# A change to a kernel

A Trainium2 kernel in raw Bass. Each change is traced through the code before it is run; then its result is given, and at the end why.

## The inputs

From the reference program:

~~~python
D_MODEL = 1024
BATCH = 1
SEQ = 512
DEPTH = 2
N_MIXERS = 2
CHUNK = 64
RMS_EPS = 1e-6
RWKV_HEAD = 64
RWKV_HEADS = D_MODEL // RWKV_HEAD
DECAY_LORA = max(32, int(round(1.8 * D_MODEL ** 0.5 / 32)) * 32)
A_LORA = max(32, int(round(1.8 * D_MODEL ** 0.5 / 32)) * 32)
GATE_LORA = max(32, int(round(0.6 * D_MODEL ** 0.8 / 32)) * 32)
GN_EPS = 64e-5
N_SHIFT_MIX = 6
SGU_BLOCK = 128
D_SGU = D_MODEL
SGU_GROUPS = 8
SGU_GROUP_DIM = D_SGU // SGU_GROUPS
LN_EPS = 1e-5
D_FF = -(-8 * D_MODEL // (3 * 256)) * 256
N_A = (DEPTH + 1) // N_MIXERS + (0 if N_MIXERS == 2 else 0)
N_B = DEPTH // N_MIXERS
DEPTH_2 = 1
D_MIX = D_MODEL
MLA_HEADS = 4
MLA_NOPE = 128
MLA_ROPE = 64
MLA_QK = MLA_NOPE + MLA_ROPE
MLA_V = 128
MLA_Q_LORA = 384
MLA_KV_LORA = 256
DIFF_HEADS = 4
DIFF_DQK = 64
DIFF_DV = 2 * DIFF_DQK
IN_MLA = MLA_Q_LORA + MLA_KV_LORA + MLA_ROPE
IN_DIFF_Q = DIFF_HEADS * 2 * DIFF_DQK
IN_DIFF_V = DIFF_HEADS * DIFF_DV
IN_COLS = IN_MLA + 2 * IN_DIFF_Q + IN_DIFF_V
def setup_inputs(seed=0):
    out = dict(first_inputs(seed))
    for name, value in second_inputs(seed + 1).items():
        if name != "x":
            out[name + "_2"] = value
    return out
def setup_inputs(seed=0):
    import zlib
    import numpy as np
    out = dict(_drawn_inputs(seed))
    spreads = {}
    factors = {'rwkv_w1': 2.992,
     'rwkv_w2': 2.965,
     'rwkv_gn_b': 2.947,
     'sgu_b_in': 4.106,
     'sgu_ln_b': 7.747,
     'ada_b_2': 8.0,
     'norm1_g_2': 8.0,
     'mla_q_lat_g_2': 8.0,
     'mla_w_q_up_2': 8.0,
     'mla_kv_lat_g_2': 8.0,
     'mla_w_kv_up_2': 5.291,
     'mla_q_g_2': 8.0,
     'mla_k_g_2': 8.0,
     'diff_q_g_2': 8.0,
     'diff_k_g_2': 8.0,
     'diff_lq1_2': 64.0,
     'diff_lk1_2': 64.0,
     'diff_lq2_2': 8.0,
     'diff_lk2_2': 8.0,
     'diff_subln_g_2': 8.0,
     'norm2_g_2': 8.0,
     'peer_w_q_2': 5.805,
     'peer_sub_keys_2': 5.794,
     'peer_u_2': 6.44,
     'peer_v_2': 5.791}
    for name, (base, spread) in spreads.items():
        noise = np.random.default_rng([zlib.crc32(name.encode()), seed]).standard_normal(out[name].shape)
        drawn = base * np.exp(spread * noise) if base else spread * noise
        out[name] = __import__('jax').numpy.asarray(drawn.astype(out[name].dtype))
    for name, factor in factors.items():
        out[name] = (out[name] * factor).astype(out[name].dtype)
    return out
~~~

## The kernel

This version passes the check below. Parts that the changes do not touch are left out, as marked.

~~~python
from contextlib import ExitStack
import numpy as np
import concourse.bass as bass
from concourse import mybir
F32 = mybir.dt.float32
R32 = mybir.dt.float32r
U8 = mybir.dt.uint8
U32 = mybir.dt.uint32
BF16 = mybir.dt.bfloat16
ALU = mybir.AluOpType
ACT = mybir.ActivationFunctionType
AX = mybir.AxisListType
T = 512
D = 1024
NT = T // 128
KD = D // 128
BASE = 16512
KB = 1024
AT_X, AT_RAW, AT_SPLIT, AT_PHASE, AT_CONST = 0, 16, 32, 56, 194
# ... lines 20 to 29 left out
        self.queue, self.at = queue, at
# ... lines 31 to 42 left out
class Queue:
# ... lines 44 to 52 left out
        before = self.done
        self.done = tok = Tok(self, len(self.items))
        self.items.append((fn, args, kw, waits, None))
        self.before = before
        return tok
    def dma(self, fn, out, in_, dsem, w=None):
        self(fn, out, in_, w=w)
        self.items[-1] = self.items[-1][:4] + (dsem.sem,)
        self.done = self.before
        dsem.value += 16
        return Landed(dsem.sem, dsem.value)
    def last(self):
        return self.done
# ... lines 66 to 70 left out
    def flush(self, eng):
        seen = {}
        for i, (fn, args, kw, waits, dsem) in enumerate(self.items):
            need = {}
            for t in waits:
                sem, value = (t.queue.sem, t.queue.rank[t.at]) if isinstance(t, Tok) else (t.sem, t.value)
# ... lines 77 to 87 left out
class Place:
    def __init__(self, ap, dsem=None):
        self.ap, self.dsem, self.busy, self.last = ap, dsem, False, []
    @property
    def free(self):
        return self.last
    @free.setter
    def free(self, toks):
        self.last, self.busy = toks, False
class Turns:
    def __init__(self, places):
        self.places, self.n = places, 0
    def get(self):
        p = self.places[self.n % len(self.places)]
        self.n += 1
        assert not p.busy
        p.busy = True
        return p
def program(nc, I, out, ctx, first="rwkv", last="peer"):
    def sem(name):
        return ctx.enter_context(nc.semaphore(name))
    M, SP = Queue(sem("s_pe")), Queue(sem("s_sp"))
    S, V, G = (Queue(sem(n), chained=True) for n in ("s_act", "s_dve", "s_pool"))
    pe, act, dve, pool, sp = nc.tensor, nc.scalar, nc.vector, nc.gpsimd, nc.sync
    def place(name, kb, shape, dt=F32):
        return nc.alloc_sbuf_tensor_at(name, shape, dt, offset=BASE + kb * KB)
    X = place("x_rows", AT_X, [128, 4, D])[:, :, :]
    raws = Turns([Place(place(f"raw{i}", AT_RAW + 4 * i, [128, 1024])[:, :], DmaSem(sem(f"s_w{i}")))
# ... lines 116 to 119 left out
    def f(kb, cols):
        if (kb, cols) not in views:
            views[kb, cols] = place(f"f{kb}_{cols}", AT_PHASE + kb, [128, cols])
        return views[kb, cols][:, :]
    def fF(kb, k=8):
        return f(kb, k * 512).rearrange("p (k t) -> p k t", k=k)
    def fT(kb):
        return f(kb, 4 * D).rearrange("p (t d) -> p t d", t=4)
    def pair(name, kb, k):
        return [place(f"{name}_{n}", AT_PHASE + kb + 2 * k * h, [128, k, 512], R32)[:, :, :]
                for h, n in enumerate("hl")]
    psum = Turns([Place(ctx.enter_context(nc.psum_tensor(f"bank{i}", [128, 512], F32))[:, :]) for i in range(8)])
# ... lines 132 to 137 left out
    ident = sb("ident", [128, 128])
# ... lines 139 to 142 left out
    gb0 = sb("gb0", [128, D])
    gb1 = sb("gb1", [128, D])
    small = sb("small", [128, 416])
# ... lines 146 to 150 left out
    s_m = DmaSem(sem("s_m"))
# ... lines 152 to 167 left out
    for v, vec in enumerate((VEC1, VEC2)):
        at = 0
# ... lines 170 to 178 left out
        b.free = [vec_ready]
    vec_ready = V(dve.tensor_copy, masks[:, :, :].rearrange("p a b -> p (a b)"), extra[:, 256:1536], w=c_all)
    extra_free = vec_ready
    def vec(name, k):
        v, at = stacks[name]
        return (vec1, vec2)[v][:, at + k:at + k + 1]
    def bcol(dst, vector, dsem, w):
        return SP.dma(sp.dma_start, dst, vector.partition_broadcast(128), dsem, w=w)
    turn = [0]
    def evac(out_, in_, w, scale=None):
        turn[0] += 1
        if turn[0] % 2:
            if scale is None:
                return S(act.copy, out_, in_, w=w)
            return S(act.activation, out_, in_, ACT.Copy, scale=scale, w=w)
        if scale is None:
            return V(dve.tensor_copy, out_, in_, w=w)
        return V(dve.tensor_scalar, out_, in_, scale, None, ALU.mult, w=w)
# ... lines 197 to 199 left out
    def plan(W, rows, n0, n1, split=True):
        groups = []
        for g0 in range(n0, n1, 512):
            gw = min(512, n1 - g0)
            per, k, group = 1024 // gw, 0, []
            while k < len(rows):
                kn = 1
                while kn < per and k + kn < len(rows) and rows[k][1] == 128 and rows[k + kn][1] == 128:
                    kn += 1
                group.append(len(chunks))
                chunks.append((W, rows, k, kn, g0, gw, split))
                k += kn
            groups.append((g0, gw, group))
        plans.append((rows, groups, split))
    def fetch():
        W, rows, k, kn, g0, gw, split = chunks[len(staged)]
        slot = raws.get()
        r0, rn = rows[k]
        dst = slot.ap[0:rn, 0:kn * gw].rearrange("p (k n) -> p k n", k=kn)
        src = W[r0:r0 + kn * rn, g0:g0 + gw].rearrange("(k p) n -> p k n", k=kn)
        here = SP.dma(sp.dma_start, dst, src, slot.dsem, w=slot.free)
        if not split:
            staged.append((dst, None, here, slot))
            return
        two = splits.get()
        hi, lo = [x[0:rn, 0:kn * gw].rearrange("p (k n) -> p k n", k=kn) for x in two.ap]
        th = S(act.copy, hi, dst, w=[here, two.free])
        tl = V(dve.tensor_tensor, lo, dst, hi.bitcast(F32), ALU.subtract, w=[th, here, two.free])
        slot.free = [th, tl]
        staged.append((hi, lo, [th, tl], two))
    def chunk(i):
# ... lines 231 to 237 stand in the diff
        nk = len(rows)
        n0 = groups[0][0]
        reads = {}
        for g0, gw, group in groups:
            cols = [(j, min(128, gw - j)) for j in range(0, gw, 128)] if kind == "F" else \
                [(j, 128) for j in range(0, 512, 128)]
            banks = [psum.get() for _ in cols]
            for c in group:
                hi, lo, here, slot = chunk(c)
                _, _, k0, kn, *_ = chunks[c]
                for k in range(k0, k0 + kn):
                    x = operand(k)
                    parts = [(hi, x[0]), (hi, x[1]), (lo, x[0])] if split else [(hi, x)]
                    toks = []
                    for (j, m), b in zip(cols, banks):
                        for n, (a, y) in enumerate(parts):
                            w = [here, deps(k), b.free if k == 0 else None]
                            fl = dict(start=k == 0 and n == 0, stop=k == nk - 1 and n == len(parts) - 1, w=w)
                            if kind == "F":
                                t = M(pe.matmul, b.ap[0:m, :], a[:, k - k0, j:j + m], y, **fl)
                            else:
                                t = M(pe.matmul, b.ap[:, 0:gw], y[:, j:j + 128], a[:, k - k0, :], **fl)
# ... lines 260 to 265 stand in the diff
                else:
                    b.free = flat(take(j // 128, g0, gw, b.ap[:, 0:gw], t))
            for _ in range(2):
                if later:
                    later.pop(0)()
        return reads
    def two_parts(src, parts, k, w, eng=None):
        th = S(act.copy, parts[0][:, k, :], src, w=w)
        return [th, V(dve.tensor_tensor, parts[1][:, k, :], src, parts[0][:, k, :].bitcast(F32), ALU.subtract,
                      w=[w, th])]
    def rows_of(n):
        return [(r, min(128, n - r)) for r in range(0, n, 128)]
    def rstd(cols, n, eps, w, view=None):
        c = small[:, cols] if view is None else view
        t = V(dve.tensor_scalar, c, c, 1.0 / n, eps, ALU.mult, ALU.add, w=w)
        t = S(act.sqrt, c, c, w=t)
        return V(dve.reciprocal, c, c, w=t)
    def rms_rows(src, n, junk, at, w):
        for tt in range(NT):
            t = S(act.activation, junk, src(tt), ACT.Square, accum_out=small[:, at + tt:at + tt + 1],
                  w=[w(tt) if callable(w) else w, ])
        return rstd(slice(at, at + NT), n, 1e-6, t)
    def to_fm(src, nft, dst, gain, w, take=None):
        out_ = []
        for ft in range(nft):
            b = psum.get()
            for tt in range(NT):
                t = M(pe.transpose, b.ap[:, tt * 128:(tt + 1) * 128], src(tt, ft), ident[:, :],
                      w=[b.free if tt == 0 else None, w(tt) if callable(w) else w])
            if take is not None:
                e = take(ft, b.ap, t)
            else:
                e = evac(dst(ft), b.ap, t, scale=gain(ft) if gain else None)
            b.free = flat(e)
            out_.append(e)
        return out_
    def split_take(dst, gain, shift=None, tmp=None, w=None):
        tw = [Place(x) for x in tmp] if tmp else None
        def take(ft, b, t):
            g = gain(ft) if gain else 1.0
            if shift is None:
                th = S(act.activation, dst[0][:, ft, :], b, ACT.Copy, scale=g, w=[t, w])
                return [th, V(dve.scalar_tensor_tensor, dst[1][:, ft, :], b, g, dst[0][:, ft, :].bitcast(F32),
                              ALU.mult, ALU.subtract, w=[t, th])]
            p = tw[ft % 2]
            e = V(dve.tensor_scalar, p.ap, b, g, shift(ft), ALU.mult, ALU.add, w=[t, p.free])
            p.free = two_parts(p.ap, dst, ft, [e, w])
            split_take.done[ft] = p.free
# ... lines 314 to 316 left out
    def norm_rows(x, tmp, w):
# ... lines 318 to 320 left out
    def norm_fm(x, tmp, dst, gain, w, shift=None, temps=None):
# ... lines 322 to 325 left out
    gb = {"free0": None, "free1": None}
# ... lines 327 to 330 left out
        for tt in range(NT):
# ... lines 332 to 341 left out
    def ffn(i, x_done):
# ... lines 343 to 346 left out
        hd = norm_fm(X, rows, h, lambda ft: vec(f"ng{i}2", ft), x_done)
        tmp = Turns([Place(f(120 + 2 * q, 512)) for q in range(8)])
        for p in tmp.places:
            p.free = [M.last()]
        ready, at = {}, {}
# ... lines 352 to 367 left out
        last = [ready[j] for j in range(nf)]
# ... lines 369 to 374 left out
    def rwkv_plan():
        W = I["rwkv_w_rkv"][0]
# ... lines 377 to 387 left out
    def rwkv(x_done):
        h, xx = fF(0), fF(16)
        xs = pair("mixed", 32, 8)
        r_, k_, ta, lw = fF(64), fF(80), fF(96), fF(112)
        v_ = fT(112)
# ... lines 393 to 395 left out
        hd = to_fm(lambda tt, ft: rows[:, tt, ft * 128:(ft + 1) * 128], KD, lambda ft: h[:, ft, :],
# ... lines 397 to 421 left out
        rt, kt, vt, wt, at, gt = {}, {}, {}, {}, {}, {}
# ... lines 423 to 429 left out
        def lora(i, width, mid):
# ... lines 431 to 436 left out
            md = {}
# ... lines 438 to 505 left out
        later.extend([lambda k=k: keys(k) for k in range(KD)])
# ... lines 507 to 514 left out
        md = lora(3, 64, ACT.Tanh)
        expand(64, md, fin_w)
        md = lora(4, 64, ACT.Copy)
# ... lines 518 to 520 left out
        md = lora(5, 160, ACT.Sigmoid)
# ... lines 522 to 560 left out
        free = [None, None]
# ... lines 562 to 565 left out
        for ch in range(4):
            cs = slice(ch * 128, (ch + 1) * 128)
            turn_bk(ch)
            for gp in range(2):
# ... lines 570 to 593 left out
                def turned(u, src, dst, w):
                    B, hv, hs = units[u]
                    b = psum.get()
                    for i in range(2):
                        t = M(pe.transpose, b.ap[:, i * 128:(i + 1) * 128], B[src][:, 2 * hv + i, :], ident[:, :],
                              w=[at_[u][src], b.free])
                    b.free = at_[u][dst] = S(act.copy, B[dst][:, hs, :], halves(b), w=[t, w])
# ... lines 601 to 663 left out
                if ch < 3:
                    b = psum.get()
                    for i, pf in enumerate(pairs):
# ... lines 667 to 672 left out
                        if ch:
                            t = M(pe.matmul, b.ap[:, o], ident[:, :], ST[:, pf, :], start=False, stop=True,
                                  skip_group_check=True)
                    bb = b.ap.rearrange("p (h x) -> p h x", h=4)
                    es = []
                    for q in range(2):
                        pr = slice(64 * q, 64 * q + 64)
# ... lines 680 to 693 left out
                def n1(steps=steps):
# ... lines 695 to 704 left out
                def n3(steps=steps, gc=gc, vo=vo, bo=bo, used=ufree):
# ... lines 706 to 708 left out
                    e2 = G(pool.tensor_tensor, v8, v8, bo, ALU.mult, w=[used, bonus_t])
# ... lines 710 to 739 left out
    def sgu(x_done):
# ... lines 741 to 743 left out
        hd = norm_fm(X, o, h, lambda ft: vec("ng10", ft), x_done)
# ... lines 745 to 756 left out
        for half in range(2):
# ... lines 758 to 772 left out
        bl = bcol(bb0, I["sgu_b_in"][0, D:2 * D], DmaSem(sem("s_bb")), start)
# ... lines 774 to 784 left out
        for tt in range(NT):
            e0 = V(dve.bn_stats, st[:, tt, 0:6], v[:, tt, 0:512], w=vd[tt, 0])
            e1 = V(dve.bn_stats, st[:, tt, 6:12], v[:, tt, 512:1024], w=vd[tt, 512])
# ... lines 788 to 792 left out
        for tt in range(NT):
# ... lines 794 to 799 left out
        for g in range(8):
            b = psum.get()
            for tt in range(NT):
                oc = b.ap[:, tt * 128:(tt + 1) * 128]
                M(pe.matmul, oc, one, bsr[:, g * 128:(g + 1) * 128], start=True, stop=False, w=[b.free, l0, o1],
                  skip_group_check=True)
# ... lines 806 to 810 left out
        od = [[] for _ in range(NT)]
        def take_o(tt, n0, n, b, t):
            e = evac(o[:, tt, n0:n0 + n], b, t)
            od[tt].append(e)
            return e
        gemm("T", lambda k: (us2[0][:, k, :], us2[1][:, k, :]), take_o, lambda k: us[k])
        return post_add(o, f(0, D), lambda tt: [od[tt], M.last()], I["norm_gains"][1, 1], x_done)
    mod = small[:, 256:304]
    def ada_plan():
        for g in range(12):
            plan(I["ada_w_2"][0], rows_of(D), g * 512, g * 512 + 512, split=False)
    def ada_units():
        sc = small[:, 240:248]
        _, at = stacks["c"]
        e0 = S(act.activation, sc, vec2[:, at:at + 8], ACT.Silu, w=vec_ready)
        _, ab = stacks["adab"]
        ends = []
        def piece(g):
            b = psum.get()
            _, groups, _ = plans[taken[0]]
            taken[0] += 1
            for c in groups[0][2]:
                w_, _, here, slot = chunk(c)
                _, _, k0, kn, *_ = chunks[c]
                for k in range(kn):
                    for j in range(4):
                        first_one = k0 + k + j == 0
                        t = M(pe.matmul, b.ap[:, j:j + 1], w_[:, k, j * 128:(j + 1) * 128],
                              sc[:, k0 + k:k0 + k + 1], start=first_one, stop=k0 + k == 7, w=[here, e0, b.free],
                              skip_group_check=True)
                slot.free = [t]
            e = V(dve.tensor_tensor, mod[:, 4 * g:4 * g + 4], b.ap[:, 0:4], vec2[:, ab + 4 * g:ab + 4 * g + 4],
                  ALU.add, w=t)
            b.free = [e]
            ends.append(e)
            if g == 11:
                for at_, col, name in ((304, 8, "n1"), (312, 32, "n2")):
                    a = stacks[name][1]
                    ends.append(V(dve.scalar_tensor_tensor, small[:, at_:at_ + 8], mod[:, col:col + 8], 1.0,
                                  vec2[:, a:a + 8], ALU.add, ALU.mult, w=ends))
        return [lambda g=g: piece(g) for g in range(12)], ends
    def gate_rows(dst, col, w):
        out_ = []
        for hf in range(2):
            b = psum.get()
            for i in range(4):
                k = hf * 4 + i
                t = M(pe.matmul, b.ap[:, i * 128:(i + 1) * 128], mod[:, col + k:col + k + 1].to_broadcast([128, 128]),
                      ident[:, :], start=True, stop=True, w=[w, b.free])
            e = V(dve.tensor_copy, dst[:, hf * 512:(hf + 1) * 512], b.ap, w=t)
            b.free = [e]
# ... lines 862 to 868 stand in the diff
    def attn(x_done, md):
        hF = pair("attnh", 0, 8)
        x2 = [x_done, md]
        hd = norm_fm(X, fT(32), hF, lambda ft: small[:, 304 + ft:305 + ft], x2, shift=lambda ft: mod[:, ft:ft + 1],
                     temps=[f(134, 512), f(136, 512)])
# ... lines 874 to 886 stand in the diff
        gq, gk, gm, gmk = (tl[:, 256 + 64 * i:320 + 64 * i] for i in range(4))
        lam = tl[:, 512:768]
        ls = tl[:, 768:776]
        SP.dma(sp.dma_start, cosr, I["k_cos"].rearrange("(t p) n -> p t n", p=128), s_m, w=start)
        SP.dma(sp.dma_start, sinr, I["k_sin"].rearrange("(t p) n -> p t n", p=128), s_m, w=start)
        for dst, src in ((gq, I["diff_q_g_2"][0]), (gk, I["diff_k_g_2"][0]), (gm, I["mla_q_g_2"][0, 128:192]),
                         (gmk, I["mla_k_g_2"][0, 128:192]), (lam[:, 0:64], I["diff_lq1_2"][0]),
# ... lines 894 to 912 stand in the diff
        ln = []
        for tt in range(NT):
# ... lines 915 to 920 stand in the diff
                   split_take(l3, lambda ft: vec("qlat", ft), w=pj_end))
        kd = to_fm(lambda tt, ft: pj[:, tt, 384 + ft * 128:384 + (ft + 1) * 128], 2, None, None,
                   lambda tt: ln[tt], split_take(l2, lambda ft: vec("kvlat", ft), w=pj_end))
        qt_ = f(71, 4 * 768).rearrange("p (t n) -> p t n", t=4)
        kv = fT(87)
        td = [[] for _ in range(NT)]
        def take_q(tt, n0, n, b, t):
            e = evac(qt_[:, tt, n0:n0 + n], b, [t, start])
            td[tt].append(e)
            return e
        def take_kv(tt, n0, n, b, t):
            e = evac(kv[:, tt, n0:n0 + n], b, [t, start])
            td[tt].append(e)
# ... lines 934 to 1098 stand in the diff
            e = V(dve.tensor_tensor, tmp[:, tt, n0:n0 + n], b, gb0[:, n0:n0 + n], ALU.mult, w=[t, g1, fence])
            xn[tt].append(V(dve.tensor_tensor, X[:, tt, n0:n0 + n], X[:, tt, n0:n0 + n], tmp[:, tt, n0:n0 + n],
                            ALU.add, w=[e, x_done]))
            return e
        gemm("T", lambda k: (mF[0][:, k, :], mF[1][:, k, :]), take_x, lambda k: mt[k])
        gb["free0"] = xn[-1]
        return [t for x in xn for t in x]
    def peer_plan():
        plan(I["peer_w_q_2"][0], rows_of(D), 0, 2048)
    def peer(x_done, md):
        hF = pair("peerh", 0, 8)
        hd = norm_fm(X, fT(32), hF, lambda ft: small[:, 312 + ft:313 + ft], [x_done, md],
                     shift=lambda ft: mod[:, 24 + ft:25 + ft], temps=[f(134, 512), f(136, 512)])
        start = [M.last(), hd, x_done]
        g2 = gate_rows(gb1[:, :], 40, [md, gb["free1"]])
        qF = fF(32, 16)
        kn_ = f(64, 2048).rearrange("p (s d) -> p s d", s=16)
        kT = f(72, 2048).rearrange("p (s n) -> p s n", s=16)
        kl = SP.dma(sp.dma_start, kn_, I["peer_sub_keys_2"][0].rearrange("h s n d -> n (h s) d"), s_m, w=start)
        kd = []
        for g in range(4):
            b = psum.get()
            for i in range(4):
                t = M(pe.transpose, b.ap[:, i * 128:(i + 1) * 128], kn_[:, g * 4 + i, :], ident[:, :],
                      w=[kl, b.free])
            e = evac(kT[:, g * 4:g * 4 + 4, :], b.ap.rearrange("p (a b) -> p a b", a=4), t)
# ... lines 1125 to 1127 left out
        def take_q(j, m, b, t):
            qd[j] = evac(qF[:, j, :], b, [t, start])
            return qd[j]
        gemm("F", lambda k: (hF[0][:, k, :], hF[1][:, k, :]), take_q, lambda k: hd[k])
# ... lines 1132 to 1142 left out
        fa, fb = take(128), take(128)
# ... lines 1144 to 1147 left out
        iot = gb0[:, 0:128]
        iob = gb0[:, 0:16]
        trs = [gb0[:, 144 + i * 128:272 + i * 128] for i in range(3)]
# ... lines 1151 to 1162 left out
        Eu = Turns([Place(place(f"eu{q}", AT_RAW + 4 * q, [128, 1024])[:, :], DmaSem(sem(f"s_eu{q}")))
# ... lines 1164 to 1166 left out
        Eg = Turns([Place(place(f"eg{q}", AT_RAW + 28 + 2 * q, [128, 512])[:, :], DmaSem(sem(f"s_eg{q}")))
# ... lines 1168 to 1172 left out
        def turn_rows(u, ul, tb):
            es = []
            for hf in range(2):
# ... lines 1176 to 1182 left out
                e2 = V(dve.tensor_tensor, tb.ap[1][:, hs], b.ap, tb.ap[0][:, hs].bitcast(F32), ALU.subtract,
# ... lines 1184 to 1199 left out
        def early_load(j):
            u = Eu.get()
            early[j] = [u, SP.dma(sp.dma_start, u.ap, Ud[:, j, :], u.dsem, w=u.free)]
        def early_turn(j):
            tb = Et.get()
            early[j] = [tb, turn_rows(*early[j], tb)]
        def early_unit(j):
# ... lines 1207 to 1212 left out
            g.free = [G.dma(pool.dma_start, Ad[j], g.ap, g.dsem, w=e)]
# ... lines 1214 to 1225 left out
        for tt in range(NT):
# ... lines 1227 to 1253 left out
            for h in range(8):
                ch = cand[:, h * 256:(h + 1) * 256]
                c3 = ch.rearrange("p (a b) -> p a b", a=16)
                b_ = V(dve.tensor_tensor, c3, s4[:, h, 0, :].unsqueeze(2).to_broadcast([128, 16, 16]),
# ... lines 1258 to 1260 left out
                b_ = V(dve.max, m0, ch, w=b_)
                b_ = V(dve.max_index, i0, m0, ch, w=b_)
                b_ = V(dve.match_replace, ch, m0, ch, -3.0e38, w=b_)
                b_ = V(dve.max, m1, ch, w=b_)
# ... lines 1265 to 1269 left out
            x1 = V(dve.tensor_single_scalar, au, fpu, 4, ALU.logical_shift_right, w=fr[-1])
            x2 = V(dve.tensor_single_scalar, bu, fpu, 15, ALU.bitwise_and, w=fr[-1])
            x1 = V(dve.tensor_copy, fa, au, w=x1)
# ... lines 1273 to 1275 left out
            for src, half, dst, xw in ((fa, 0, ii, x1), (fb, 1, jj, x2)):
                s3 = src.rearrange("p (h k) -> p h k", h=8)
                for h in range(8):
                    c3 = cand[:, h * 256:(h + 1) * 256].rearrange("p (k a) -> p k a", k=16)
                    e1 = V(dve.tensor_tensor, c3, s3[:, h, :].unsqueeze(2).to_broadcast([128, 16, 16]),
                           iob.unsqueeze(1).to_broadcast([128, 16, 16]), ALU.is_equal, w=[e, xw, it])
                    e1 = V(dve.tensor_tensor, c3, c3, f4[:, h, half, :].unsqueeze(1).to_broadcast([128, 16, 16]),
# ... lines 1283 to 1328 left out
        fence = [written, awritten, M.last(), V.last(), S.last(), G.last(), start]
        NG = 64
        def slots(kb, n, name, cols):
            return Turns([Place(f(kb + q * cols // 256, cols), DmaSem(sem(f"{name}{q}"))) for q in range(n)])
# ... lines 1333 to 1362 left out
        def loads(g):
# ... lines 1364 to 1369 left out
            for x in range(2):
                if 2 * g < NEARLY:
                    u = gl.get()
                    us.append((u, SP.dma(sp.dma_start, u.ap, Ad[2 * g + x], u.dsem, w=u.free)))
                else:
                    u = Ub.get()
                    us.append((u, SP.dma(sp.dma_start, u.ap, Ud[:, 2 * g + x, :], u.dsem, w=u.free)))
                v = Vb.get()
                vl = SP.dma(sp.dma_start, v.ap, Vd[:, 2 * g + x, :], v.dsem, w=v.free)
# ... lines 1379 to 1417 left out
        for tt in range(NT):
# ... lines 1419 to 1427 left out
    md = "attn" in run or "peer" in run
# ... lines 1429 to 1437 left out
        core_work, md = ada_units()
# ... lines 1439 to 1453 left out
    SP(sp.nop, w=od)
# ... lines 1455 to 1506 left out
~~~

## The check

Each version is built for the chip and then run in the instruction-level simulator with its race detector on. The run must end, and the outputs must be finite and agree with the reference within bounds. A version can fail by a data race, a semaphore race, a deadlock, NaN or inf, wrong values, a read of memory that it has not written, or a refusal by the build. The simulator fills memory that was never written with NaN and refuses most reads of bytes that still belong to an earlier tile.

## Change 1, to the kernel above

~~~diff
--- before.py
+++ after.py
@@ -231,7 +231,7 @@
         while len(staged) < min(i + 1 + AHEAD, len(chunks)):
             fetch()
         return staged[i]
-    later = []
+    later, beside = [], []
     def gemm(kind, operand, take, deps):
         rows, groups, split = plans[taken[0]]
         taken[0] += 1
@@ -260,6 +260,8 @@
                         toks.append(t)
                     reads[k] = t
                 slot.free = [t]
+                if beside:
+                    beside.pop(0)()
             for (j, m), b, t in zip(cols, banks, toks):
                 if kind == "F":
                     b.free = flat(take((g0 - n0 + j) // 128, m, b.ap[0:m, :], t))
@@ -862,7 +864,8 @@
             out_.append(e)
         return out_
     def attn_plan():
-        plan(I["w_in_2"][0], rows_of(D), 0, 2240)
+        for n0, n1 in ((512, 1536), (0, 512), (1536, 2048), (2048, 2240)):
+            plan(I["w_in_2"][0], rows_of(D), n0, n1)
         plan(I["mla_w_q_up_2"][0], rows_of(384), 0, 768)
         plan(I["mla_w_kv_up_2"][0], rows_of(256), 0, 1024)
         plan(I["w_out_2"][0], rows_of(D), 0, D)
@@ -874,13 +877,6 @@
         start = M.last()
         pj = f(32, 4 * 2240).rearrange("p (t n) -> p t n", t=4)
         pd = [[] for _ in range(NT)]
-        def take_p(tt, n0, n, b, t):
-            e = evac(pj[:, tt, n0:n0 + n], b, [t, start])
-            pd[tt].append(e)
-            return e
-        gemm("T", lambda k: (hF[0][:, k, :], hF[1][:, k, :]), take_p, lambda k: hd[k])
-        pj_end = M.last()
-        lat2 = pair("lats", 0, 5)
         tl = f(67, 1024)
         cosr = tl[:, 0:128].rearrange("p (t n) -> p t n", t=4)
         sinr = tl[:, 128:256].rearrange("p (t n) -> p t n", t=4)
@@ -894,19 +890,46 @@
                          (lam[:, 64:128], I["diff_lk1_2"][0]), (lam[:, 128:192], I["diff_lq2_2"][0]),
                          (lam[:, 192:256], I["diff_lk2_2"][0])):
             ml = SP.dma(sp.dma_start, dst, src.partition_broadcast(128), s_m, w=start)
-        e = V(dve.tensor_tensor, lam[:, 0:64], lam[:, 0:64], lam[:, 64:128], ALU.mult, w=ml)
-        e2 = V(dve.tensor_tensor, lam[:, 128:192], lam[:, 128:192], lam[:, 192:256], ALU.mult, w=ml)
-        e = V(dve.reduce_sum, ls[:, 0:1], lam[:, 0:64], AX.X, w=e)
-        e2 = V(dve.reduce_sum, ls[:, 1:2], lam[:, 128:192], AX.X, w=e2)
-        e = S(act.activation, ls[:, 0:2], ls[:, 0:2], ACT.Exp, w=[e, e2])
-        e = V(dve.tensor_tensor, ls[:, 2:3], ls[:, 1:2], ls[:, 0:1], ALU.subtract, w=e)
-        lam_t = V(dve.tensor_scalar, ls[:, 2:3], ls[:, 2:3], -0.2, None, ALU.add, w=e)
-        wk = f(119, 4096)
-        junk = wk[:, 0:1024]
+        wk, wm = f(119, 4096), f(103, 4096)
         rs = small[:, 320:416].rearrange("p (t n) -> p t n", t=4)
+        rd = small[:, 0:64].rearrange("p (t n) -> p t n", t=4)
+        def take_p(tt, n0, n, b, t):
+            e = evac(pj[:, tt, n0:n0 + n], b, [t, start])
+            pd[tt].append(e)
+            return e
+        def in_proj():
+            return gemm("T", lambda k: (hF[0][:, k, :], hF[1][:, k, :]), take_p, lambda k: hd[k])
+        def bc(v_, n, m):
+            return v_.unsqueeze(2).to_broadcast([128, n, m])
+        def rope(v_, n, tt, r_, g_, tmp, w):
+            e = V(dve.tensor_tensor, v_, v_, bc(r_, n, 64), ALU.mult, w=w)
+            e = V(dve.tensor_tensor, v_, v_, g_.unsqueeze(1).to_broadcast([128, n, 64]), ALU.mult, w=[e, ml])
+            c1 = cosr[:, tt].unsqueeze(1).to_broadcast([128, n, 32])
+            s1 = sinr[:, tt].unsqueeze(1).to_broadcast([128, n, 32])
+            ta, tb = (tmp[:, 256 * i:256 * i + n * 32].rearrange("p (s n) -> p s n", s=n) for i in range(2))
+            x1, x2_ = v_[:, :, 0:32], v_[:, :, 32:64]
+            pa = V(dve.tensor_tensor, ta, x2_, s1, ALU.mult, w=e)
+            pb = V(dve.tensor_tensor, tb, x1, s1, ALU.mult, w=e)
+            pc = V(dve.tensor_tensor, x1, x1, c1, ALU.mult, w=pb)
+            pd_ = V(dve.tensor_tensor, x2_, x2_, c1, ALU.mult, w=pa)
+            return [V(dve.tensor_tensor, x1, x1, ta, ALU.subtract, w=pc),
+                    V(dve.tensor_tensor, x2_, x2_, tb, ALU.add, w=pd_)]
+        roped = {}
+        def rope_diff(tt, half):
+            v_ = pj[:, tt, 704 + 512 * half:1216 + 512 * half].rearrange("p (s n) -> p s n", s=8)
+            jd = wk[:, 512 * half:512 * half + 512].rearrange("p (s n) -> p s n", s=8)
+            r_ = rd[:, tt, 8 * half:8 * half + 8]
+            e = S(act.activation, jd, v_, ACT.Square, w=[pd[tt], start])
+            e = V(dve.tensor_reduce, r_, jd, AX.X, ALU.add, w=e)
+            e = rstd(None, 64, 1e-6, e, view=r_)
+            roped[tt, half] = rope(v_, 8, tt, r_, (gq, gk)[half], wk[:, 1024:1536], e)
+        in_proj()
+        beside.extend([lambda tt=tt: rope_diff(tt, 0) for tt in range(NT)])
+        in_proj()
+        junk = wm[:, 0:1024]
         for tt in range(NT):
-            e = S(act.activation, junk[:, 0:384], pj[:, tt, 0:384], ACT.Square, accum_out=rs[:, tt, 0:1],
-                  w=[pd[tt], start])
+            S(act.activation, junk[:, 0:384], pj[:, tt, 0:384], ACT.Square, accum_out=rs[:, tt, 0:1],
+              w=[pd[tt], start])
             e2 = S(act.activation, junk[:, 384:640], pj[:, tt, 384:640], ACT.Square, accum_out=rs[:, tt, 1:2], w=None)
         e = rstd(None, 384, 1e-6, e2, view=rs[:, :, 0])
         e2 = rstd(None, 256, 1e-6, e2, view=rs[:, :, 1])
@@ -915,6 +938,11 @@
             a = V(dve.tensor_scalar, pj[:, tt, 0:384], pj[:, tt, 0:384], rs[:, tt, 0:1], None, ALU.mult, w=[e, e2])
             a2 = V(dve.tensor_scalar, pj[:, tt, 384:640], pj[:, tt, 384:640], rs[:, tt, 1:2], None, ALU.mult, w=e2)
             ln.append([a, a2])
+        in_proj()
+        beside.extend([lambda tt=tt: rope_diff(tt, 1) for tt in range(NT)])
+        in_proj()
+        pj_end = M.last()
+        lat2 = pair("lats", 0, 5)
         l3 = [x[:, 0:3, :] for x in lat2]
         l2 = [x[:, 3:5, :] for x in lat2]
         qd = to_fm(lambda tt, ft: pj[:, tt, ft * 128:(ft + 1) * 128], 3, None, None, lambda tt: [ln[tt], start],
@@ -934,165 +962,181 @@
             return e
         gemm("T", lambda k: (l3[0][:, k, :], l3[1][:, k, :]), take_q, lambda k: qd[k])
         gemm("T", lambda k: (l2[0][:, k, :], l2[1][:, k, :]), take_kv, lambda k: kd[k])
-        rd = small[:, 0:64].rearrange("p (t n) -> p t n", t=4)
-        fin = []
-        for tt in range(NT):
-            q4 = qt_[:, tt, :].rearrange("p (h n) -> p h n", h=4)
-            k4 = kv[:, tt, :].rearrange("p (h n) -> p h n", h=4)
-            jq = junk[:, 0:768].rearrange("p (h n) -> p h n", h=4)
-            jk = wk[:, 768:1792].rearrange("p (h n) -> p h n", h=4)
-            jd = wk[:, 1792:2816 + 64]
-            e = S(act.activation, jq, q4, ACT.Square, w=[td[tt], fin])
-            e1 = S(act.activation, jk, k4, ACT.Square, w=None)
-            e2 = S(act.activation, jd, pj[:, tt, 640:1728], ACT.Square, w=None)
-            r0 = V(dve.tensor_reduce, rs[:, tt, 0:4], jq[:, :, 0:128], AX.X, ALU.add, w=[e, ln])
-            r1 = V(dve.tensor_reduce, rs[:, tt, 4:8], jq[:, :, 128:192], AX.X, ALU.add, w=e)
-            r2 = V(dve.tensor_reduce, rs[:, tt, 8:12], jk[:, :, 0:128], AX.X, ALU.add, w=e1)
-            r3 = V(dve.tensor_reduce, rs[:, tt, 12:13], jd[:, 0:64], AX.X, ALU.add, w=e2)
-            r4 = V(dve.tensor_reduce, rd[:, tt, :], jd[:, 64:1088].rearrange("p (s n) -> p s n", s=16), AX.X,
-                   ALU.add, w=e2)
-            a = rstd(None, 128, 1e-6, [r0], view=rs[:, tt, 0:4])
-            b_ = rstd(None, 64, 1e-6, [r1], view=rs[:, tt, 4:8])
-            c_ = rstd(None, 128, 1e-6, [r2], view=rs[:, tt, 8:12])
-            d_ = rstd(None, 64, 1e-6, [r3], view=rs[:, tt, 12:13])
-            f_ = rstd(None, 64, 1e-6, [r4], view=rd[:, tt, :])
-            def bc(v_, n, m):
-                return v_.unsqueeze(2).to_broadcast([128, n, m])
-            m = [V(dve.tensor_tensor, q4[:, :, 0:128], q4[:, :, 0:128], bc(rs[:, tt, 0:4], 4, 128), ALU.mult, w=a),
-                 V(dve.tensor_tensor, k4[:, :, 0:128], k4[:, :, 0:128], bc(rs[:, tt, 8:12], 4, 128), ALU.mult, w=c_)]
-            d16 = pj[:, tt, 704:1728].rearrange("p (s n) -> p s n", s=16)
-            kp = pj[:, tt, 640:704].rearrange("p (s n) -> p s n", s=1)
-            segs = [(q4[:, :, 128:192], 4, rs[:, tt, 4:8], gm, b_), (kp, 1, rs[:, tt, 12:13], gmk, d_),
-                    (d16[:, 0:8], 8, rd[:, tt, 0:8], gq, f_), (d16[:, 8:16], 8, rd[:, tt, 8:16], gk, f_)]
-            for v_, n, r_, g_, wt_ in segs:
-                e = V(dve.tensor_tensor, v_, v_, bc(r_, n, 64), ALU.mult, w=wt_)
-                e = V(dve.tensor_tensor, v_, v_, g_.unsqueeze(1).to_broadcast([128, n, 64]), ALU.mult, w=[e, ml])
-                c1 = cosr[:, tt].unsqueeze(1).to_broadcast([128, n, 32])
-                s1 = sinr[:, tt].unsqueeze(1).to_broadcast([128, n, 32])
-                ta = wk[:, 2880:2880 + n * 32].rearrange("p (s n) -> p s n", s=n)
-                tb = wk[:, 3136:3136 + n * 32].rearrange("p (s n) -> p s n", s=n)
-                tc = wk[:, 3392:3392 + n * 32].rearrange("p (s n) -> p s n", s=n)
-                x1, x2_ = v_[:, :, 0:32], v_[:, :, 32:64]
-                pa = V(dve.tensor_tensor, ta, x2_, s1, ALU.mult, w=[e, fin])
-                pb = V(dve.tensor_tensor, tb, x1, s1, ALU.mult, w=e)
-                pc = V(dve.tensor_tensor, x1, x1, c1, ALU.mult, w=pb)
-                pd_ = V(dve.tensor_tensor, x2_, x2_, c1, ALU.mult, w=pa)
-                fa = V(dve.tensor_tensor, x1, x1, ta, ALU.subtract, w=pc)
-                fb = V(dve.tensor_tensor, x2_, x2_, tb, ALU.add, w=pd_)
-                fin = [fa, fb]
-                m += fin
-            fin = m + [e2]
+        while beside:
+            beside.pop(0)()
+        lat = M.last()
+        e = V(dve.tensor_tensor, lam[:, 0:64], lam[:, 0:64], lam[:, 64:128], ALU.mult, w=ml)
+        e2 = V(dve.tensor_tensor, lam[:, 128:192], lam[:, 128:192], lam[:, 192:256], ALU.mult, w=ml)
+        e = V(dve.reduce_sum, ls[:, 0:1], lam[:, 0:64], AX.X, w=e)
+        e2 = V(dve.reduce_sum, ls[:, 1:2], lam[:, 128:192], AX.X, w=e2)
+        e = S(act.activation, ls[:, 0:2], ls[:, 0:2], ACT.Exp, w=[e, e2])
+        e = V(dve.tensor_tensor, ls[:, 2:3], ls[:, 1:2], ls[:, 0:1], ALU.subtract, w=e)
+        lam_t = V(dve.tensor_scalar, ls[:, 2:3], ls[:, 2:3], -0.2, None, ALU.add, w=e)
+        dqk = fF(119)
+        roped_all = list(roped.values())
+        dd = to_fm(lambda tt, ft: pj[:, tt, 704 + ft * 128:832 + ft * 128], 8, lambda ft: dqk[:, ft, :], None,
+                   roped_all)
+        negm = f(26, 128)
+        nm = SP.dma(sp.dma_start, negm, I["k_negm"], s_m, w=lat)
         qn, kn_ = fF(103, 4), fF(111, 4)
         qp = fF(16, 4)
         kpe = f(24, 512)
-        dqk = fF(119)
-        lat = M.last()
-        d1 = to_fm(lambda tt, ft: qt_[:, tt, ft * 192:ft * 192 + 128], 4, lambda ft: qn[:, ft, :],
-                   lambda ft: vec("qg", 0), [fin, lat])
-        d2 = to_fm(lambda tt, ft: kv[:, tt, ft * 256:ft * 256 + 128], 4, lambda ft: kn_[:, ft, :],
-                   lambda ft: vec("kg", 0), fin)
-        d3 = to_fm(lambda tt, ft: pj[:, tt, 704 + ft * 128:832 + ft * 128], 8, lambda ft: dqk[:, ft, :], None, fin)
-        d4 = []
-        for hh in range(5):
-            b = psum.get()
-            for tt in range(NT):
-                src = qt_[:, tt, hh * 192 + 128:hh * 192 + 192] if hh < 4 else pj[:, tt, 640:704]
-                t = M(pe.transpose, b.ap[0:64, tt * 128:(tt + 1) * 128], src, ident[:, :], w=[fin, b.free])
-            e = evac((qp[0:64, hh, :] if hh < 4 else kpe[0:64, :]), b.ap[0:64, :], t)
-            b.free = [e]
-            d4.append(e)
-        ready = [d1, d2, d3, d4]
-        cmt = M.last()
-        negm = f(26, 128)
-        nm = SP.dma(sp.dma_start, negm, I["k_negm"], s_m, w=lat)
         mixed_ = fT(0)
-        ptm = [f(71 + 2 * i, 512) for i in range(8)]
-        pp = Turns([Place(ptm[i]) for i in range(4)])
-        pt = Turns([Place(ptm[4 + i]) for i in range(3)])
+        mla = []
+        normed = []
+        def norm_mla(tt):
+            q4 = qt_[:, tt, :].rearrange("p (h n) -> p h n", h=4)
+            k4 = kv[:, tt, :].rearrange("p (h n) -> p h n", h=4)
+            kp = pj[:, tt, 640:704].rearrange("p (s n) -> p s n", s=1)
+            jq = wm[:, 0:768].rearrange("p (h n) -> p h n", h=4)
+            jk = wm[:, 768:1280].rearrange("p (h n) -> p h n", h=4)
+            jp = wm[:, 1280:1344]
+            e = S(act.activation, jq, q4, ACT.Square, w=[td[tt], normed[-1:]])
+            e1 = S(act.activation, jk, k4[:, :, 0:128], ACT.Square, w=None)
+            e2 = S(act.activation, jp, pj[:, tt, 640:704], ACT.Square, accum_out=rs[:, tt, 12:13], w=None)
+            r0 = V(dve.tensor_reduce, rs[:, tt, 0:4], jq[:, :, 0:128], AX.X, ALU.add, w=[e, ln])
+            r1 = V(dve.tensor_reduce, rs[:, tt, 4:8], jq[:, :, 128:192], AX.X, ALU.add, w=e)
+            r2 = V(dve.tensor_reduce, rs[:, tt, 8:12], jk, AX.X, ALU.add, w=e1)
+            h1 = V(dve.tensor_scalar, rs[:, tt, 0:4], rs[:, tt, 0:4], 0.5, None, ALU.mult, w=[r0, r1, r2])
+            h2 = V(dve.tensor_scalar, rs[:, tt, 8:12], rs[:, tt, 8:12], 0.5, None, ALU.mult, w=h1)
+            a = rstd(None, 64, 1e-6, [h1, h2, e2], view=rs[:, tt, 0:13])
+            m = [V(dve.tensor_tensor, q4[:, :, 0:128], q4[:, :, 0:128], bc(rs[:, tt, 0:4], 4, 128), ALU.mult, w=a),
+                 V(dve.tensor_tensor, k4[:, :, 0:128], k4[:, :, 0:128], bc(rs[:, tt, 8:12], 4, 128), ALU.mult, w=a)]
+            m += rope(q4[:, :, 128:192], 4, tt, rs[:, tt, 4:8], gm, wm[:, 1536:2048], a)
+            m += rope(kp, 1, tt, rs[:, tt, 12:13], gmk, wm[:, 2048:2560], a)
+            normed.append([m, e2])
+        def turn_mla():
+            c1 = to_fm(lambda tt, ft: qt_[:, tt, ft * 192:ft * 192 + 128], 4, lambda ft: qn[:, ft, :],
+                       lambda ft: vec("qg", 0), [normed, lat])
+            c2 = to_fm(lambda tt, ft: kv[:, tt, ft * 256:ft * 256 + 128], 4, lambda ft: kn_[:, ft, :],
+                       lambda ft: vec("kg", 0), [normed])
+            mla.extend([c1, c2])
+            for hh in range(5):
+                b = psum.get()
+                for tt in range(NT):
+                    src = qt_[:, tt, hh * 192 + 128:hh * 192 + 192] if hh < 4 else pj[:, tt, 640:704]
+                    t = M(pe.transpose, b.ap[0:64, tt * 128:(tt + 1) * 128], src, ident[:, :],
+                          w=[normed, lat, b.free])
+                e = evac((qp[0:64, hh, :] if hh < 4 else kpe[0:64, :]), b.ap[0:64, :], t)
+                b.free = [e]
+                mla.append(e)
+        gf = [gb["free0"], gb["free1"]]
+        ptm = [f(83, 512), f(85, 512), f(28, 512), f(30, 512), gb0[:, 0:512], gb0[:, 512:1024]]
+        pp = Turns([Place(x) for x in ptm])
+        pt = Turns([Place(x) for x in (f(135, 512), gb1[:, 0:512], gb1[:, 512:1024])])
         for p in pp.places + pt.places:
-            p.free = [cmt]
-        col = [0]
+            p.free = [lat, gf]
         st_ = small[:, 0:64]
+        ss = small[:, 224:240]
         md_ = []
-        def softmax(terms, qt, n, scale, base, extra_w):
+        def softmax(terms, qt, n, scale, base, w):
             b = psum.get()
             for i, (l_, r__) in enumerate(terms):
                 M(pe.matmul, b.ap[:, 0:n], l_[:, qt * 128:(qt + 1) * 128], r__[:, 0:n], start=i == 0, stop=False,
-                  w=[b.free, ready, lam_t], skip_group_check=True)
+                  w=[b.free, w], skip_group_check=True)
             t = M(pe.matmul, b.ap[:, n - 128:n], ident[:, :], negm, start=False, stop=True, w=nm,
                   skip_group_check=True)
-            e = V(dve.reduce_max, st_[:, base:base + 1], b.ap[:, 0:n], AX.X, w=[t, extra_w])
+            e = V(dve.reduce_max, st_[:, base:base + 1], b.ap[:, 0:n], AX.X, w=[t, uses[base // 4]])
             e = V(dve.tensor_scalar, st_[:, base + 1:base + 2], st_[:, base:base + 1], -scale, None, ALU.mult, w=e)
             p = pp.get()
             e = S(act.activation, p.ap[:, 0:n], b.ap[:, 0:n], ACT.Exp, bias=st_[:, base + 1:base + 2], scale=scale,
                   accum_out=st_[:, base + 2:base + 3], w=[e, p.free])
             b.free = [e]
-            e = V(dve.reciprocal, st_[:, base + 2:base + 3], st_[:, base + 2:base + 3], w=e)
             return p, e
-        uses = [None] * 16
-        def pv(p, n, w, vsrc, qt):
+        uses = [roped_all] * 16
+        def turned(p, n, w):
             b = psum.get()
-            nb_ = n // 128
-            for j in range(nb_):
+            for j in range(n // 128):
                 t = M(pe.transpose, b.ap[:, j * 128:(j + 1) * 128], p.ap[:, j * 128:(j + 1) * 128], ident[:, :],
                       w=[w, b.free])
             p.free = [t]
             q = pt.get()
             e = evac(q.ap[:, 0:n], b.ap[:, 0:n], [t, q.free])
             b.free = [e]
+            return q, e
+        def pv(q, n, w, vsrc):
             b = psum.get()
+            nb_ = n // 128
             for j in range(nb_):
                 t = M(pe.matmul, b.ap[:, 0:128], q.ap[:, j * 128:(j + 1) * 128], vsrc(j), start=j == 0,
-                      stop=j == nb_ - 1, w=[e, b.free])
+                      stop=j == nb_ - 1, w=[w, b.free])
             q.free = [t]
             return b, t
-        n_use = 0
+        n_use = [0]
+        def slot():
+            n_use[0] += 1
+            return (n_use[0] - 1) % 16
+        def mla_unit(qt, hh):
+            n, u = (qt + 1) * 128, slot()
+            base = 4 * u
+            p, e = softmax([(qn[:, hh, :], kn_[:, hh, :]), (qp[0:64, hh, :], kpe[0:64, :])], qt, n, 192 ** -0.5,
+                           base, mla)
+            r = V(dve.reciprocal, st_[:, base + 2:base + 3], st_[:, base + 2:base + 3], w=e)
+            yield
+            q, e = turned(p, n, e)
+            yield
+            b, t = pv(q, n, e, lambda j: kv[:, j, hh * 256 + 128:hh * 256 + 256])
+            e = V(dve.tensor_scalar, mixed_[:, qt, hh * 128:(hh + 1) * 128], b.ap[:, 0:128],
+                  st_[:, base + 2:base + 3], None, ALU.mult, w=[t, r])
+            b.free = [e]
+            md_.append(e)
+            uses[u] = e
+        def diff_unit(qt, hh):
+            n, ps = (qt + 1) * 128, []
+            for s in range(2):
+                u = slot()
+                pr = slice(64 * s, 64 * s + 64)
+                p, e = softmax([(dqk[pr, hh, :], dqk[pr, 4 + hh, :])], qt, n, 64 ** -0.5, 4 * u, dd)
+                ps.append((p, e, 4 * u, u))
+            yield
+            (p1, e1, b1, u1), (p2, e2, b2, u2) = ps
+            s1 = st_[:, b1 + 2:b1 + 3]
+            r1 = V(dve.reciprocal, st_[:, b1 + 3:b1 + 4], s1, w=e1)
+            r = V(dve.reciprocal, st_[:, b2 + 3:b2 + 4], st_[:, b2 + 2:b2 + 3], w=e2)
+            r = V(dve.tensor_scalar, st_[:, b2 + 3:b2 + 4], st_[:, b2 + 3:b2 + 4], s1, ls[:, 2:3], ALU.mult,
+                  ALU.mult, w=[r, lam_t])
+            e = V(dve.scalar_tensor_tensor, p1.ap[:, 0:n], p2.ap[:, 0:n], st_[:, b2 + 3:b2 + 4], p1.ap[:, 0:n],
+                  ALU.mult, ALU.add, w=r)
+            p2.free = [e]
+            yield
+            q, e = turned(p1, n, e)
+            yield
+            b, t = pv(q, n, e, lambda j: pj[:, j, 1728 + hh * 128:1856 + hh * 128])
+            mo = mixed_[:, qt, 512 + hh * 128:640 + hh * 128]
+            e = V(dve.tensor_scalar, mo, b.ap[:, 0:128], st_[:, b1 + 3:b1 + 4], None, ALU.mult, w=[t, r1])
+            b.free = [e]
+            uses[u1] = uses[u2] = e
+            k = 4 * qt + hh
+            sq.append(S(act.activation, wm[:, 3072 + 128 * (k % 8):3200 + 128 * (k % 8)] if not mla else
+                        f(83, 512)[:, 0:128], mo, ACT.Square, accum_out=ss[:, k:k + 1], w=[e, sq[-8:]]))
+        sq = []
+        todo = [diff_unit(qt, hh) for qt in range(NT) for hh in range(4)]
+        todo += [mla_unit(qt, hh) for qt in range(NT) for hh in range(4)]
+        going, at = [], 0
+        for step in range(len(todo) + 4):
+            if step in (1, 3, 5, 7):
+                norm_mla((step - 1) // 2)
+            if step == 12:
+                turn_mla()
+            if step < len(todo):
+                going.append(todo[step])
+            for u in going[::-1]:
+                if next(u, 0) == 0:
+                    going.remove(u)
+        assert not going
+        gb["free1"] = [M.last(), md_]
+        e = rstd(None, 128, 1e-6, sq, view=ss)
         for qt in range(NT):
-            n = (qt + 1) * 128
             for hh in range(4):
-                base = 4 * (n_use % 8)
-                p, e = softmax([(qn[:, hh, :], kn_[:, hh, :]), (qp[0:64, hh, :], kpe[0:64, :])], qt, n, 192 ** -0.5,
-                               base, uses[n_use % 8])
-                b, t = pv(p, n, e, lambda j: kv[:, j, hh * 256 + 128:hh * 256 + 256], qt)
-                e = V(dve.tensor_scalar, mixed_[:, qt, hh * 128:(hh + 1) * 128], b.ap[:, 0:128],
-                      st_[:, base + 2:base + 3], None, ALU.mult, w=[t, pj_end])
-                b.free = [e]
-                md_.append(e)
-                uses[n_use % 8] = e
-                n_use += 1
-        for qt in range(NT):
-            n = (qt + 1) * 128
-            for hh in range(4):
-                ps = []
-                for s in range(2):
-                    base = 4 * (n_use % 8)
-                    pr = slice(64 * s, 64 * s + 64)
-                    p, e = softmax([(dqk[pr, hh, :], dqk[pr, 4 + hh, :])], qt, n, 64 ** -0.5, base,
-                                   uses[n_use % 8])
-                    ps.append((p, e, base, n_use % 8))
-                    n_use += 1
-                (p1, e1, b1, u1), (p2, e2, b2, u2) = ps
-                e1 = V(dve.tensor_scalar, p1.ap[:, 0:n], p1.ap[:, 0:n], st_[:, b1 + 2:b1 + 3], None, ALU.mult, w=e1)
-                e2 = V(dve.tensor_scalar, p2.ap[:, 0:n], p2.ap[:, 0:n], st_[:, b2 + 2:b2 + 3], ls[:, 2:3], ALU.mult,
-                       ALU.mult, w=e2)
-                e1 = V(dve.tensor_tensor, p1.ap[:, 0:n], p1.ap[:, 0:n], p2.ap[:, 0:n], ALU.add, w=[e1, e2])
-                p2.free = [e1]
-                b, t = pv(p1, n, e1, lambda j: pj[:, j, 1728 + hh * 128:1856 + hh * 128], qt)
                 mo = mixed_[:, qt, 512 + hh * 128:640 + hh * 128]
-                e = V(dve.tensor_copy, mo, b.ap[:, 0:128], w=[t, pj_end])
-                b.free = [e]
-                e = S(act.activation, ptm[7][:, 0:128], mo, ACT.Square, accum_out=st_[:, b1 + 3:b1 + 4],
-                      w=[e, cmt])
-                e = rstd(None, 128, 1e-6, e, view=st_[:, b1 + 3:b1 + 4])
-                e = V(dve.tensor_scalar, mo, mo, st_[:, b1 + 3:b1 + 4], 0.8, ALU.mult, ALU.mult, w=e)
-                uses[u1] = uses[u2] = e
-                md_.append(e)
+                md_.append(V(dve.tensor_scalar, mo, mo, ss[:, 4 * qt + hh:4 * qt + hh + 1], 0.8, ALU.mult, ALU.mult,
+                             w=e))
         fence = [M.last(), md_]
         mF = pair("attno", 103, 8)
         gain8 = vec("subln", 0)
         mt = to_fm(lambda tt, ft: mixed_[:, tt, ft * 128:(ft + 1) * 128], 8, None, None, fence,
                    split_take(mF, lambda ft: gain8 if ft >= 4 else 1.0, w=fence))
-        g1 = gate_rows(gb0[:, :], 16, [md, gb["free0"]])
+        g1 = gate_rows(gb0[:, :], 16, [md, fence])
         xn = [[] for _ in range(NT)]
         tmp = fT(87)
         def take_x(tt, n0, n, b, t):
~~~

### Trace

1. The hunks in order.
   - `beside` list: called once per chunk inside `gemm`, after `slot.free = [t]`.
   - `attn_plan`: `w_in_2` is split into column ranges 512-1536, 0-512, 1536-2048 and 2048-2240.
   - The projection is taken through four `in_proj()` calls. `wk` (phase KB 119-135), `wm` (103-119), `rs` and `rd` are named earlier.
   - `rope`/`rope_diff` work in place on `pj`, with scratch in `wk` and statistics in `small[:, 0:64]`.
   - The latent squares move their junk to `wm`. `lat2` is created after the fourth `in_proj`.
   - The lambda arithmetic moves after `lat`, and `dqk` is transposed early.
   - `norm_mla`, `turn_mla` and the generators `mla_unit`/`diff_unit` are new. So are `ss` (`small` 224-240), the uses of `gb0`/`gb1` as scratch, and the addresses of `pp` (now six places, four before) and `pt` (three, as before).
   - The `gate_rows(gb0…)` wait changes to `fence`.

2. Plans. 512-1536 gives two groups of width 512, four chunks each. 0-512 gives four chunks and 1536-2048 gives four. 2048-2240 has `gw`=192, `per`=5, so chunks of 5 and 3 k-tiles; 5*192=960 fits a raw slot of 1024. There are four plans and four `in_proj()` calls, then q-up and kv-up, so the `taken` order matches. `take_p` receives absolute `g0`, so `pj` columns are right.

3. Does `rope_diff(tt, 0)` read columns before they exist? It reads 704-1216, written by the first call; `pd[tt]` holds those evacuations when the closure runs. Half 1 reads 1216-1728, which needs the third call, and its closures are queued after that. Two run in the fourth call (two chunks). The other two run in the q-up gemm, whose three chunks suffice.

4. Can `jd` be overwritten while V still reduces it? S runs Square(tt), then the sqrt inside `rstd`, which waits for V work after the reduce. Square(tt+1) follows that sqrt on the chained S queue. `wk[:, 1024:1536]` is used by V only. `wk[0:1536]` is KB 119-125, clear of the `norm_fm` temps at 134-138.

5. `s_m`: can a wait on `ml` be met by the `nm` DMA? `nm` waits for `lat`. `lat` follows the transposes of `ln`, which follow V's first wait on `ml` in `rope_diff`. So all `ml` increments have landed before `nm` is issued, and the later `ml` waits are already true.

6. Map after `lat`: `mixed_` 0-16, `qp` 16-24, `kpe` 24-26, `negm` 26-26.5, `pp` at 28-32, `pj` 32-67, `tl` 67-71, `qt_` 71-83, `pp` at 83-87, `kv` 87-103, `wm`/`qn`/`kn_` 103-119, `dqk` 119-135, `pt` 135-137. `dqk` replaces `wk` and its transposes wait for `roped_all`. The gb halves wait for `gf`. These allocations do not collide, except where `wm` and `qn`/`kn_` share bytes by design.

7. Ring counts. `pp`: unit s takes indices 2s and 2s+1 modulo 6. Unit s-3 held the same ones; its p2 was freed at step s-2 and its p1 at step s-1. The assertion holds. Step 16 takes index 32, place 2, whose last holder is unit 13's p1, freed at step 15. `pt`: at step 17 units 16 and 15 both take a place while unit 14 holds one, so three are held, which is allowed. Generators end after three or four calls, and 36 steps drain them.

8. `st_`: `base//4` runs 0-15. `uses` starts as `roped_all`, so `rd` is finished with before its bytes are reused.

9. Junk of the subln squares: `wm[:, 3072 + 128*(k%8)…] if not mla else f(83, 512)[:, 0:128]`. Before step 12 the output is at 115-119. `norm_mla` reaches only column 2560 of `wm`, so it is clear. At step 12 `turn_mla` fills `mla`, so from then on the junk goes to `f(83, 512)[:, 0:128]`. Who else owns those bytes? `ptm = [f(83, 512), …]` makes them place 0 of `pp`.

10. Run step 12. `turn_mla()` runs first. Then newest first: unit 12 takes `pp` indices 24 and 25, places 0 and 1. Its exp for s=0 writes `f(83,512)[:, 0:512]` (qt=3, n=512). Unit 11 combines, unit 10 is turned, and unit 9 does its last stage: k=9, `mla` is true, so S writes Square into `f(83,512)[:, 0:128]`. Its waits are `[e, sq[-8:]]`: V's write of `mo` for unit 9 and older squares. Nothing refers to `pp` place 0. S order places this write after exp(12), over live probabilities.

11. Is the next reader ordered against it? At step 13, unit 12's `scalar_tensor_tensor` on V reads and writes `p1.ap[:, 0:n]`. Its wait is `r`, which leads back to exp(12, s=0), exp(12, s=1) and `lam_t`, all earlier on S than Square(9). Could an earlier V instruction bring the order indirectly? The only V work between is softmax(13), whose banks are those used eight gets back. Step 12 makes 4+4+5+2+1+1=17 gets, so these are numbers 9 and 10 counting from 0. Both belong to the `hh` loop of `turn_mla`, evacuated before Square(9). `uses` holds V tokens. No path leads from Square(9) to the combine. In the other direction, Square(9) waits only for V's `mo` of unit 9, issued before the combine. So a write on S and a read-write on V of the same bytes are unordered. The Trainium skill says engines are unsynchronised except through semaphores.

12. A second instance: at step 13, Square(10) follows V's `mo` of unit 10, hence the combine of unit 12, and overwrites the combined row block. At step 14 `turned(p1, …)` on M waits for the combine token only, and its bank's earlier user gives no token of Square(10). Unordered again, and whenever the square lands first the attention rows are wrong.

13. Remaining places. In `turn_mla`, `kn_[:, 2, :]` starts at 115, where Square(8) wrote. Its evacuation waits only for transposes. If the alternation puts it on V it is unordered with that S write; the starting count of `turn` depends on lines left out, so this stays open. The 0.5 scaling in `norm_mla` turns a mean over 64 into one over 128 for the nope parts. `ss` gets all 16 columns before `rstd`. `gate_rows` on `gb0` waits for `fence`, and `gb["free1"]` holds `M.last()` and `md_`.

14. Weighing: the `f(83, 512)` overlap does not depend on any hidden parity and occurs in every run of `attn`. It also damages values, but the unordered pair of accesses is met at the access itself, before any output is compared. Forecast: a data race between the ScalarE Square junk and the VectorE combine (or the TensorE transpose) on `pp` place 0.

Verdict before the run: it fails with a data race (chance of passing: 6 in 100).

### Result

The version failed with a data race.

~~~text
RaceCondition: Single-core race (core 0)
READ(f83_512_135) without proper synchronization with prior op WRITE(f83_512_135) which is Activation instruction #1178, but this READ is only synchronized with Activation instructions through #1177.
Prior Instruction I-24222 : ACT Activation wait:S[s_act]>=1177 out=[dt.float32@f83_512_135_set:[[512, 128], [1, 128]], dt.float32@small_67_set+233:[[416, 128], [1, 1]]] in=[dt.float32@f0_4096_69_set+2688:[[4096, 128], [1, 128]], 0, 1, 0] func=ActivationFunctionType.Square  update:S[s_act]++1
Current Instruction I-31614 : DVE TensorScalarPtr wait:S[s_dve]>=1554 out=[dt.float32@f83_512_135_set:[[512, 128], [1, 512]]] in=[dt.float32@f85_512_136_set:[[512, 128], [1, 512]], dt.float32@small_67_set+39:[[416, 128], [1, 1]], dt.float32@f83_512_135_set:[[512, 128], [1, 512]]] op0=AluOpType.mult reverse0=False op1=AluOpType.add reverse1=False apply_transpose=False is_tensor_scalar_addr=False is_scalar_tensor_tensor=True is_tensor_tensor_scan=False negate_second_output=False  update:S[s_dve]++1
~~~

## Trying a fix

Steps 9 to 11 found it. ACT #1178 accumulates into `small` +233, so k=9, while `mo` offset 2688 is qt=2, hh=1. I-31614 uses +39 and `f85_512_136`, hence unit 12's combine. The kn_[:, 2, :] overlap of step 13 is mended too.

~~~diff
--- before.py
+++ after.py
@@ -1108,6 +1108,5 @@
             uses[u1] = uses[u2] = e
             k = 4 * qt + hh
-            sq.append(S(act.activation, wm[:, 3072 + 128 * (k % 8):3200 + 128 * (k % 8)] if not mla else
-                        f(83, 512)[:, 0:128], mo, ACT.Square, accum_out=ss[:, k:k + 1], w=[e, sq[-8:]]))
+            sq.append(S(act.activation, f(27, 128), mo, ACT.Square, accum_out=ss[:, k:k + 1], w=[e, sq[-8:]]))
         sq = []
         todo = [diff_unit(qt, hh) for qt in range(NT) for hh in range(4)]
~~~

`f(27, 128)` covers phase KB 27 to 27.5, between `negm` and `f(28, 512)`. Its last owner is `hF`; each Square waits for `mo`, which follows the projection matmuls. Successive junk writes are ordered on the chained S queue. Both overlaps disappear without extra space. The remaining risk is a fault in the MLA units or the tail, which the stop at unit 12 may have hidden, including wrong values. Chance of passing: 85 in 100.

The patched version passed the check.

The pass confirms that the f(83, 512) clash is gone and that no second fault hid behind it in this check; the patched version was not run on a chip. The patch cures the fault: no other printed use holds 27 to 27.5 while the squares run. It gives up only the eight rotating junk blocks, whose writes the chained S queue already ordered. The `kn_` overlap, which the same line removes, did not race in the failing version, as the hindsight shows.

## Why change 1 failed

The rule comes from the code and the message: a scratch write must go to bytes that hold no live value, and it must be ordered, by tokens or by its own queue, with every other access to those bytes. The Square wrote over live values and was not ordered with the combine. Before the change its junk went to `ptm[7]`, which lay outside both rings: `pp` held `ptm[0]` to `ptm[3]` and `pt` held `ptm[4]` to `ptm[6]`.

On a chip the values would be at risk too. The Square overwrites live probabilities, or the combined rows before they are transposed, unless it lands after those transposes, and the skill's overview calls unsynchronised access to the same memory a real hazard. Wrong values themselves were not run.

The trace in hindsight. Steps 9 to 11 decided it, and they hold but for a slip in step 11: `lam_t` is a VectorE token, and only the Exp before it is on S, which changes nothing. Step 12's second pair, Square(10) against the transpose, was not reached by the failing run; the patched version removes it by the same line. Step 13's doubt about `kn_[:, 2, :]` rested on the left-out starting count of `turn`. The message settles it. The combine's newest ScalarE wait is for exp(12, s=1), so that is #1177, and Square(9) is #1178. The evacuation in `turned` of unit 10 stands between the two in the code, so it went to VectorE. The evacuation of `kn_[:, 2, :]` is seven calls of `evac` earlier, hence on ScalarE, where the chained queue puts it after Square(8). The patched version takes that junk out of `wm`, so it no longer depends on the alternation.

To carry over. When a rewrite gives a throwaway output a new address, above all one that changes with program state, check it against every other use of those bytes. For a place of a rotating pool, find the unit that holds it at that step. Same-engine order after the producer does not protect a consumer on another engine.
